# How the residual stream reaches the output y: direct stores from the half-row SBUF buffers in place of DRAM-to-DRAM copies, with their semaphores and waits

A Trainium2 kernel in raw Bass, reviewed for correctness before it was run.

## The reference

~~~python
import jax, jax.numpy as jnp
from jax import lax
import numpy as np
D_MODEL = 1024
BATCH = 1
SEQ = 512
DEPTH = 1
DEC_BATCH = 8
DEC_SEQ = 4
PAST_LEN = 2048
PAGE_SIZE = 128
HEAD_DIM = 64
N_Q_HEADS = 16
N_KV_HEADS = 2
GQA_GROUP = N_Q_HEADS // N_KV_HEADS
WINDOW = 128
ROPE_THETA = 10000.0
POOL_WIDTH = D_MODEL
POOL_WINDOWS = (2, 4, 8, 16)
N_POOL_GROUPS = len(POOL_WINDOWS)
POOL_GROUP_WIDTH = POOL_WIDTH // N_POOL_GROUPS
POOL_STATE_LEN = max(POOL_WINDOWS) - 1
N_EXPERT_GROUPS = 4
EXPERTS_PER_GROUP = 8
N_EXPERTS = N_EXPERT_GROUPS * EXPERTS_PER_GROUP
TOP_K_INNER = 2
D_EXPERT = 512
MOE_BLOCK = 128
RMS_EPS = 1e-6
Q_W = N_Q_HEADS * HEAD_DIM
KV_W = N_KV_HEADS * HEAD_DIM
OFF_K = Q_W
OFF_V = OFF_K + KV_W
OFF_U = OFF_V + KV_W
OFF_GA = OFF_U + POOL_WIDTH
OFF_GP = OFF_GA + D_MODEL
IN_W = OFF_GP + D_MODEL
kernel_name = 'hybrid_swa_sink_pool_hmoe_step'
def rms_norm(x, g):
    xf = x.astype(jnp.float32)
    y = xf * lax.rsqrt(jnp.mean(xf * xf, axis=-1, keepdims=True) + RMS_EPS)
    return (y * g.astype(jnp.float32)).astype(x.dtype)
def rope(x, pos):
    half = HEAD_DIM // 2
    inv = ROPE_THETA ** (-jnp.arange(half, dtype=jnp.float32) * (2.0 / HEAD_DIM))
    ang = pos.astype(jnp.float32)[:, None] * inv[None, :]
    cos = jnp.cos(ang)[None, :, None, :]
    sin = jnp.sin(ang)[None, :, None, :]
    xf = x.astype(jnp.float32)
    x1, x2 = xf[..., :half], xf[..., half:]
    return jnp.concatenate([x1 * cos - x2 * sin, x2 * cos + x1 * sin], axis=-1).astype(x.dtype)
def sink_window_attention(q, k, v, q_pos, k_pos, sinks):
    s = jnp.einsum('bnqhgd,bnkhd->bnhgqk', q.astype(jnp.float32), k.astype(jnp.float32)) * (HEAD_DIM ** -0.5)
    rel = q_pos[:, :, None] - k_pos[:, None, :]
    mask = (rel >= 0) & (rel < WINDOW) & (k_pos[:, None, :] >= 0)
    s = jnp.where(mask[None, :, None, None], s, -jnp.inf)
    sink = sinks.astype(jnp.float32).reshape(N_KV_HEADS, GQA_GROUP)[None, None, :, :, None, None]
    m = jnp.maximum(jnp.max(s, axis=-1, keepdims=True), sink)
    p = jnp.exp(s - m)
    denom = jnp.sum(p, axis=-1, keepdims=True) + jnp.exp(sink - m)
    return jnp.einsum('bnhgqk,bnkhd->bnqhgd', p / denom, v.astype(jnp.float32))
def multiscale_pool(ext, first_pos, n_out):
    B, R, _ = ext.shape
    e = ext.astype(jnp.float32).reshape(B, R, N_POOL_GROUPS, POOL_GROUP_WIDTH)
    csum = jnp.concatenate([jnp.zeros_like(e[:, :1]), jnp.cumsum(e, axis=1)], axis=1)
    rows = jnp.arange(R - n_out, R, dtype=jnp.int32)
    pos = first_pos + rows
    means = []
    for g, w in enumerate(POOL_WINDOWS):
        lo = jnp.maximum(rows + 1 - w, 0)
        c = csum[:, :, g]
        window_sum = c[:, R - n_out + 1:] - jnp.take(c, lo, axis=1)
        count = jnp.minimum(w, pos + 1).astype(jnp.float32)
        means.append(window_sum / count[None, :, None])
    return jnp.stack(means, axis=2) - e[:, R - n_out:]
def hier_moe(h, w_route_group, b_route_group, w_route_expert, b_route_expert, w_gate, w_up, w_down):
    N, D = h.shape
    hf = h.astype(jnp.float32)
    g_prob = jax.nn.softmax(hf @ w_route_group.astype(jnp.float32) + b_route_group.astype(jnp.float32), axis=-1)
    g_w, g_idx = lax.top_k(g_prob, 1)
    e_logits = (hf @ w_route_expert.astype(jnp.float32) + b_route_expert.astype(jnp.float32)).reshape(N, N_EXPERT_GROUPS, EXPERTS_PER_GROUP)
    e_logits = e_logits[jnp.arange(N), g_idx[:, 0]]
    top_l, top_i = lax.top_k(e_logits, TOP_K_INNER)
    comb = g_w * jax.nn.softmax(top_l, axis=-1)
    eid = g_idx * EXPERTS_PER_GROUP + top_i
    A = N * TOP_K_INNER
    flat_e = eid.reshape(A)
    flat_tok = jnp.arange(A, dtype=jnp.int32) // TOP_K_INNER
    flat_w = comb.reshape(A)
    order = jnp.argsort(flat_e)
    se, stok, sw = flat_e[order], flat_tok[order], flat_w[order]
    counts = jnp.bincount(flat_e, length=N_EXPERTS)
    starts = jnp.cumsum(counts) - counts
    pcounts = (counts + MOE_BLOCK - 1) // MOE_BLOCK * MOE_BLOCK
    pends = jnp.cumsum(pcounts)
    pstarts = pends - pcounts
    dest = pstarts[se] + jnp.arange(A, dtype=jnp.int32) - starts[se]
    n_blocks = -(-(A + N_EXPERTS * (MOE_BLOCK - 1)) // MOE_BLOCK)
    xp = jnp.zeros((n_blocks * MOE_BLOCK, D), h.dtype).at[dest].set(h[stok])
    block_e = jnp.minimum(jnp.searchsorted(pends, jnp.arange(n_blocks, dtype=jnp.int32) * MOE_BLOCK, side='right'), N_EXPERTS - 1)
    def expert_block(args):
        xb, e = args
        return (jax.nn.silu(xb @ w_gate[e]) * (xb @ w_up[e])) @ w_down[e]
    yp = lax.map(expert_block, (xp.reshape(n_blocks, MOE_BLOCK, D), block_e)).reshape(n_blocks * MOE_BLOCK, D)
    out = jnp.zeros((N, D), jnp.float32).at[stok].add(yp[dest].astype(jnp.float32) * sw[:, None])
    return out.astype(h.dtype)
def decoder_layer(x, start, past_k, past_v, past_u, w):
    B, S, _ = x.shape
    pos = start + jnp.arange(S, dtype=jnp.int32)
    h = rms_norm(x, w['norm_mix_g'])
    z = h @ w['w_in']
    q = z[..., :OFF_K].reshape(B, S, N_Q_HEADS, HEAD_DIM)
    k = z[..., OFF_K:OFF_V].reshape(B, S, N_KV_HEADS, HEAD_DIM)
    v = z[..., OFF_V:OFF_U].reshape(B, S, N_KV_HEADS, HEAD_DIM)
    u = z[..., OFF_U:OFF_GA]
    ga = z[..., OFF_GA:OFF_GP]
    gp = z[..., OFF_GP:]
    q = rope(rms_norm(q, w['q_norm_g']), pos)
    k = rope(rms_norm(k, w['k_norm_g']), pos)
    if past_k is None:
        nb = S // WINDOW
        qb = q.reshape(B, nb, WINDOW, N_KV_HEADS, GQA_GROUP, HEAD_DIM)
        kb = k.reshape(B, nb, WINDOW, N_KV_HEADS, HEAD_DIM)
        vb = v.reshape(B, nb, WINDOW, N_KV_HEADS, HEAD_DIM)
        shift = lambda t: jnp.concatenate([jnp.zeros_like(t[:, :1]), t[:, :-1]], axis=1)
        k_band = jnp.concatenate([shift(kb), kb], axis=2)
        v_band = jnp.concatenate([shift(vb), vb], axis=2)
        q_pos = pos.reshape(nb, WINDOW)
        k_pos = jnp.concatenate([q_pos - WINDOW, q_pos], axis=1)
        new_k, new_v = k[:, -WINDOW:], v[:, -WINDOW:]
        ext, first = u, start
        new_u = u[:, -POOL_STATE_LEN:]
    else:
        k_all = jnp.concatenate([past_k.astype(k.dtype), k], axis=1)
        v_all = jnp.concatenate([past_v.astype(v.dtype), v], axis=1)
        qb = q.reshape(B, 1, S, N_KV_HEADS, GQA_GROUP, HEAD_DIM)
        k_band, v_band = k_all[:, None], v_all[:, None]
        q_pos = pos[None]
        k_pos = jnp.concatenate([start - WINDOW + jnp.arange(WINDOW, dtype=jnp.int32), pos])[None]
        new_k, new_v = k_all[:, -WINDOW:], v_all[:, -WINDOW:]
        ext = jnp.concatenate([past_u.astype(u.dtype), u], axis=1)
        first = start - POOL_STATE_LEN
        new_u = ext[:, -POOL_STATE_LEN:]
    attn = sink_window_attention(qb, k_band, v_band, q_pos, k_pos, w['attn_sinks']).reshape(B, S, Q_W).astype(x.dtype)
    pooled = multiscale_pool(ext, first, S)
    pooled = jnp.einsum('bsgc,gcd->bsgd', pooled, w['pool_mix_w'].astype(jnp.float32)).reshape(B, S, POOL_WIDTH)
    pooled = (pooled * w['pool_scale'].astype(jnp.float32)).astype(x.dtype)
    merged = jax.nn.sigmoid(ga) * (attn @ w['w_attn_branch']) + jax.nn.sigmoid(gp) * (pooled @ w['w_pool_branch'])
    x = x + merged @ w['w_out']
    hn = rms_norm(x, w['norm_ffn_g']).reshape(B * S, D_MODEL)
    x = x + hier_moe(hn, w['w_route_group'], w['b_route_group'], w['w_route_expert'], w['b_route_expert'],
                     w['w_expert_gate'], w['w_expert_up'], w['w_expert_down']).reshape(B, S, D_MODEL)
    return x, new_k, new_v, new_u
def setup_inputs(seed: int = 0) -> dict:
    key = jax.random.key(seed)
    ks = jax.random.split(key, 24)
    L = DEPTH
    C = POOL_GROUP_WIDTH
    nrm = lambda k, shape, scale: jax.random.normal(k, shape, jnp.float32) * scale
    return {
        'x_prompt': nrm(ks[0], (BATCH, SEQ, D_MODEL), 1.0),
        'x_sample': nrm(ks[1], (DEC_BATCH, DEC_SEQ, D_MODEL), 1.0),
        'cache_k': nrm(ks[2], (L, DEC_BATCH, WINDOW, N_KV_HEADS, HEAD_DIM), 1.0),
        'cache_v': nrm(ks[3], (L, DEC_BATCH, WINDOW, N_KV_HEADS, HEAD_DIM), 1.0),
        'state_pool': nrm(ks[4], (L, DEC_BATCH, POOL_STATE_LEN, POOL_WIDTH), 1.0),
        'norm_mix_g': 1.0 + nrm(ks[5], (L, D_MODEL), 0.05),
        'w_in': nrm(ks[6], (L, D_MODEL, IN_W), D_MODEL ** -0.5),
        'q_norm_g': 1.0 + nrm(ks[7], (L, HEAD_DIM), 0.05),
        'k_norm_g': 1.0 + nrm(ks[8], (L, HEAD_DIM), 0.05),
        'attn_sinks': nrm(ks[9], (L, N_Q_HEADS), 1.0),
        'w_attn_branch': nrm(ks[10], (L, Q_W, D_MODEL), Q_W ** -0.5),
        'pool_mix_w': nrm(ks[11], (L, N_POOL_GROUPS, C, C), C ** -0.5),
        'pool_scale': 1.0 + nrm(ks[12], (L, POOL_WIDTH), 0.1),
        'w_pool_branch': nrm(ks[13], (L, POOL_WIDTH, D_MODEL), POOL_WIDTH ** -0.5),
        'w_out': nrm(ks[14], (L, D_MODEL, D_MODEL), D_MODEL ** -0.5),
        'norm_ffn_g': 1.0 + nrm(ks[15], (L, D_MODEL), 0.05),
        'w_route_group': nrm(ks[16], (L, D_MODEL, N_EXPERT_GROUPS), D_MODEL ** -0.5),
        'b_route_group': nrm(ks[17], (L, N_EXPERT_GROUPS), 0.01),
        'w_route_expert': nrm(ks[18], (L, D_MODEL, N_EXPERTS), D_MODEL ** -0.5),
        'b_route_expert': nrm(ks[19], (L, N_EXPERTS), 0.01),
        'w_expert_gate': nrm(ks[20], (L, N_EXPERTS, D_MODEL, D_EXPERT), D_MODEL ** -0.5),
        'w_expert_up': nrm(ks[21], (L, N_EXPERTS, D_MODEL, D_EXPERT), D_MODEL ** -0.5),
        'w_expert_down': nrm(ks[22], (L, N_EXPERTS, D_EXPERT, D_MODEL), D_EXPERT ** -0.5),
    }
def reference(x_prompt, x_sample, cache_k, cache_v, state_pool, norm_mix_g, w_in, q_norm_g, k_norm_g,
              attn_sinks, w_attn_branch, pool_mix_w, pool_scale, w_pool_branch, w_out, norm_ffn_g,
              w_route_group, b_route_group, w_route_expert, b_route_expert, w_expert_gate, w_expert_up,
              w_expert_down):
    xp, xs = x_prompt, x_sample
    kp, vp, up, ksl, vsl, usl = [], [], [], [], [], []
    for l in range(DEPTH):
        w = dict(norm_mix_g=norm_mix_g[l], w_in=w_in[l], q_norm_g=q_norm_g[l], k_norm_g=k_norm_g[l],
                 attn_sinks=attn_sinks[l], w_attn_branch=w_attn_branch[l], pool_mix_w=pool_mix_w[l],
                 pool_scale=pool_scale[l], w_pool_branch=w_pool_branch[l], w_out=w_out[l],
                 norm_ffn_g=norm_ffn_g[l], w_route_group=w_route_group[l], b_route_group=b_route_group[l],
                 w_route_expert=w_route_expert[l], b_route_expert=b_route_expert[l],
                 w_expert_gate=w_expert_gate[l], w_expert_up=w_expert_up[l], w_expert_down=w_expert_down[l])
        xp, nk, nv, nu = decoder_layer(xp, 0, None, None, None, w)
        kp.append(nk); vp.append(nv); up.append(nu)
        xs, nk, nv, nu = decoder_layer(xs, PAST_LEN, cache_k[l], cache_v[l], state_pool[l], w)
        ksl.append(nk); vsl.append(nv); usl.append(nu)
    return (xp, xs, jnp.stack(kp), jnp.stack(vp), jnp.stack(up), jnp.stack(ksl), jnp.stack(vsl), jnp.stack(usl))
_drawn_inputs = setup_inputs
def setup_inputs(seed=0):
    import zlib
    import numpy as np
    out = dict(_drawn_inputs(seed))
    spreads = {}
    factors = {'q_norm_g': 3.873, 'attn_sinks': 4.606, 'b_route_group': 6.363, 'b_route_expert': 5.149}
    for name, (base, spread) in spreads.items():
        noise = np.random.default_rng([zlib.crc32(name.encode()), seed]).standard_normal(out[name].shape)
        drawn = base * np.exp(spread * noise) if base else spread * noise
        out[name] = __import__('jax').numpy.asarray(drawn.astype(out[name].dtype))
    for name, factor in factors.items():
        out[name] = (out[name] * factor).astype(out[name].dtype)
    return out
~~~

## The kernel before

This version passed the check below.

Parts that the change does not touch are left out, as marked.

~~~python
from contextlib import ExitStack
import numpy as np
import concourse.bass as bass
from concourse import mybir
ALU = mybir.AluOpType
ACT = mybir.ActivationFunctionType
AX_X = mybir.AxisListType.X
F32 = mybir.dt.float32
BF16 = mybir.dt.bfloat16
U32 = mybir.dt.uint32
I32 = mybir.dt.int32
P = 128
D = 1024
KD = D // P
SEQ = 512
DEC_B, DEC_S = 8, 4
DEC = DEC_B * DEC_S
T = SEQ + DEC
NT = 5
ROWS = [P, P, P, P, DEC]
HALF = T // 2
PAST_LEN = 2048
HD = 64
NKV, NI = 2, 8
NH = NKV * NI
WIN = 128
POOL_W = (2, 4, 8, 16)
PAST_U = 15
KV_OFF, U_OFF, GA_OFF, GP_OFF = 1024, 1280, 2304, 3328
EPS = 1e-6
NG, EG = 4, 8
NE = NG * EG
DE = 512
JX, JH = D // P, DE // P
C = 64
ROWS_SORTED = 2 * T
NOV = (ROWS_SORTED - 1) // C
NOBODY = 1024
N_CHUNK = 11
UNROLL = 10
MASKED = -1.0e30
NEVER = -3.0e38
ORDER = [4, 0, 1, 2, 3]
UP = 16
USEG = UP + DEC_S
UW = UP + SEQ + DEC_B * USEG
CONST = {}
# ... lines 48 to 53 left out
NCONST = _at
NFIRST = CONST["dec_mask"][0]
def constants():
# ... lines 57 to 60 left out
    put("ident", np.eye(P))
    m = np.full((P, 4, 160), MASKED, np.float32)
    for row in range(P):
        bb, s = row // 64, row % DEC_S
        for g in range(4):
            m[row, g, s + 1:128] = 0
            first = 128 + (2 * g + bb) * DEC_S
            m[row, g, first:first + s + 1] = 0
    put("dec_mask", m.reshape(P, -1))
# ... lines 70 to 95 left out
def build(nc, a, o):
    with ExitStack() as ctx:
        def sb(name, shape, dt=F32):
            return ctx.enter_context(nc.sbuf_tensor(name, shape, dt))
        def sem(name):
            return ctx.enter_context(nc.semaphore(name))
# ... lines 102 to 117 left out
        ARENA = 50688
# ... lines 119 to 138 left out
        RING_W = 32704
# ... lines 140 to 151 left out
        q_decT = area(47360, DEC_B, NI, DEC_S)
        u_decT = area(47616, KD, DEC)
        x_cols = [area(19584 + t * D, KD, ROWS[t]) for t in range(NT)]
        x_first = [area(27200 + t * D, D) for t in range(NT)]
# ... lines 156 to 163 left out
        q_rows = [area(25472 + s * 512, 512) for s in range(3)]
        kcT = area(7616, DEC_B, P + DEC)
        vc_rows = area(8896, DEC_B, P)
        probs = [area(at, 2048) for at in (11968, 23936)]
        probsT = [area(at, 512) for at in (14016, 14528, 25984, 26496)]
        d_probs = area(11968, 4, 256)
        w_out = [area(4096 * c, KD, 512) for c in range(2)]
        x_dec = const[:, CONST["cos"][0]:CONST["cos"][0] + D]
        x_halves = [area(at, 512) for at in (13888, 14400, 48256, 48768)]
        pick = area(12288, 2, NT, 3, NE)
        hit = area(13248, 2, NT, C)
        w_route = area(14912, KD, NG + NE)
        SCRATCH, SCRATCH_END = 50304, 50656
        x2T = [area(49280 + 512 * c, 4, P) for c in range(2)]
        dec_x2T = area(49280, KD, DEC)
        CHUNK_AT = [8192] + [19584 + 4096 * c for c in range(7)] + [0, 4096, 15488]
        EARLY = 8
# ... lines 181 to 199 left out
        ps = ctx.enter_context(nc.psum_tensor("ps", [P, 8, 512], F32))
# ... lines 201 to 205 left out
        x2_rows = nc.dram_tensor("x2_rows", (T, D), F32, kind="Internal").ap()
# ... lines 207 to 265 left out
        inv_ready = sem("inv_ready")
        pT_ready = sem("pT_ready")
        pT_taken = [sem("pT_taken_dve"), sem("pT_taken_act")]
        o_ready = sem("o_ready")
        o_taken = sem("o_taken")
        mix_ready = sem("mix_ready")
        mix_taken = sem("mix_taken")
        wo_in = sem("wo_in")
        out_ready = sem("out_ready")
        x2_ready = sem("x2_ready")
        ssq2_ready = sem("ssq2_ready")
        half_ms_ready = sem("half_ms_ready")
        first_logits = sem("first_logits")
        rstd2_ready = sem("rstd2_ready")
        turned = sem("turned")
        x2T_taken = sem("x2T_taken")
        x2T_last = sem("x2T_last")
        route_scaled = sem("route_scaled")
        rank_ready = sem("rank_ready")
        logits_taken = sem("logits_taken")
        root2_ready = sem("root2_ready")
        logit_ready = sem("logit_ready")
        gexp_ready = sem("gexp_ready")
        choice_ready = sem("choice_ready")
        count_ready = sem("count_ready")
        hit_ready = sem("hit_ready")
        list_ready = sem("list_ready")
        weights_listed = sem("weights_listed")
        rows_listed = sem("rows_listed")
        dec_out_rows = sem("dec_out_rows")
        half_rows = [sem(f"half_rows{b}") for b in range(4)]
        last_rows = sem("last_rows")
        item_ready = sem("item_ready")
        chunk_in = [sem(f"chunk_in{s}") for s in range(N_CHUNK)]
        x_full = [sem(f"x_full{s}") for s in range(2)]
        item_own = sem("item_own")
        xe_ready = sem("xe_ready")
        xe_taken = sem("xe_taken")
        ga_used = sem("ga_used")
        gu_ready = sem("gu_ready")
        silu_ready = sem("silu_ready")
        hid_ready = sem("hid_ready")
        hidT_ready = sem("hidT_ready")
        hidT_taken = sem("hidT_taken")
        dn_ready = sem("dn_ready")
        y_taken = [sem("y_taken_dve"), sem("y_taken_act")]
        y_out = [sem(f"y_out{s}") for s in range(2)]
        passed_pe, passed_pool, passed_sp, passed_dve, passed_act = (sem(f"passed_{e}") for e in ("pe", "pool", "sp", "dve", "act"))
        kv_out = sem("kv_out")
        nu_out = sem("nu_out")
        y_start = [sem(f"y_start{n}") for n in range(4)]
        N_CONST = 6
        STEPS = (NE - 2) // UNROLL
        def slot(n, *shape):
            return area(w_slot[n % 2], *shape)
        N_UNIT = 20
        U, GA, GP, POOL, ATTN = range(5)
        BANKS = [(7, 6), (0, 1), (2, 3), (4, 5)]
        def kind(n):
            return n // 4
        def tiles_of(n):
            return 2 * (n % 4), 2 * (n % 4) + 1
        def pair_of(n):
            return max(n - 8, 0) % 4
        def banks(n):
            return BANKS[pair_of(n)]
        def before_it(n):
            return n - 1 if n <= 8 else n - 4 if n >= 12 else None
        def parts_of(n):
            return (h_parts, h_parts, h_parts, mixed_parts, attn_parts)[kind(n)]
        MIX_ENTRY = 8
        def entry(n):
            return n if n < MIX_ENTRY else n + 1
        def entry_slot(e):
            return (e + 2) % 4
        def entry_landed(e):
            return 16 * (e // 4 + 1)
        def entry_words(e):
            return RING_W + 2048 * entry_slot(e)
        def blocks(n):
            at = entry_words(entry(n))
            return {c: area(at + 512 * j, 4, P) for j, c in enumerate(("11", "12", "21", "22"))}
        product_order = [(n, q) for n in range(9) for q in "1267534"] + [(9, q) for q in "12675"] \
            + [(n - j, q) for n in range(10, N_UNIT) for j, q in ((0, "1"), (0, "2"), (1, "3"), (1, "4"), (0, "6"), (0, "7"), (0, "5"))] \
            + [(N_UNIT - 1, "3"), (N_UNIT - 1, "4")]
        done = {nq: i + 1 for i, nq in enumerate(product_order)}
        def unit_in(i):
            return None if i == 7 else i + 1 if i < 7 else 8
        tile_of = [0, 1, 2, 3, 4] + 2 * [4, 0, 1, 2, 3]
        DECODE = 4
        N_GROUP = 9
        def group(i):
            n = i if i < DECODE else i - 1
            b, g = n // 2, n % 2
            return b, g, (P if b == 0 else 2 * P), ([0] if b == 0 else [b - 1, b])
        halves = [1 if i == DECODE else 2 for i in range(N_GROUP)]
        first_half = [sum(halves[:i]) for i in range(N_GROUP + 1)]
        turns = [(i, v, kb) for i in range(N_GROUP)
                 for v, kb in ([(None, 0), (None, 1)] if i == DECODE else
                               [(v, kb) for v in range(NKV) for kb in range(len(group(i)[3]))])]
        first_turn = [next(k for k, turn in enumerate(turns) if turn[0] == i) for i in range(N_GROUP)] + [len(turns)]
        POOL_BLOCKS = {0: (0, 1), 1: (2,), 2: (3,), 3: (4, 5), 4: (6,), 5: (7,)}
# ... lines 368 to 391 left out
        def out_bank(h):
            return h % 4
        def x_half(h):
            return x_halves[(h - 1) % 4]
        def half_cols(v, h):
            j, c = half_of(h)
            t = ORDER[j]
            return v[t * P:(t + 1) * P, c * 512:(c + 1) * 512]
        LAST = 2 * NT - 2
# ... lines 401 to 415 left out
        def _(sp):
# ... lines 417 to 432 left out
            sp.dma_start(slot(1, KD, NKV, 256), a["w_q"][0]).then_inc(w_full[1], 16)
            sp.dma_start(x_first[3], a["x"][3 * P:SEQ, :]).then_inc(x_in[3], 16)
            for q in range(4):
                sp.dma_start(x_first[4][DEC * q:DEC * (q + 1), :], a["x"][SEQ:, :]).then_inc(x_in[4], 16)
            sp.dma_start(const[:, NFIRST:], a["const"][:, NFIRST:]).then_inc(const_in, 16)
            sp.dma_start(p_scale[:], a["p_scale"]).then_inc(const_in, 16)
            sp.dma_start(sinks[:].rearrange("p v i -> p (v i)"), a["sinks"].partition_broadcast(P)).then_inc(const_in, 16)
            sp.dma_start(dec_sink[:, 0:1], a["dec_sinks"]).then_inc(const_in, 16)
            sp.dma_start(r_bias[:, 0:NG], a["b_group"].partition_broadcast(P)).then_inc(const_in, 16)
            sp.dma_start(r_bias[:, NG:], a["b_expert"].partition_broadcast(P)).then_inc(const_in, 16)
            sp.wait_ge(w_used, 1)
            sp.dma_start(slot(2, KD, NKV, 256), a["w_q"][1]).then_inc(w_full[0], 16)
            def load_entry(e):
                words = area(entry_words(e), 2048)
                src = a["w_mix"] if e == MIX_ENTRY else a["w_pair"][e if e < MIX_ENTRY else e - 1]
                sp.dma_start(words, src).then_inc(w_in[entry_slot(e)], 16)
            sp.wait_ge(ssq_ready, NT)
            sp.dma_start(uT[:, :, UP + SEQ:], a["state_T"]).then_inc(state_in, 16)
            sp.wait_ge(w_used, 2)
            load_entry(0)
            load_entry(1)
            sp.wait_ge(w_used, 3)
            load_entry(2)
            load_entry(3)
            sp.dma_start(kcT[:, :, 0:P], a["cache_kT"]).then_inc(cache_in, 16)
            sp.dma_start(vc_rows, a["cache_v"].rearrange("b w c -> w b c")).then_inc(cache_in, 16)
            for e in range(4, N_UNIT + 1):
                if e - 4 == MIX_ENTRY:
                    sp.wait_ge(mix_ready, 2 * KD)
                else:
                    n = e - 4 if e - 4 < MIX_ENTRY else e - 5
                    sp.wait_ge(prod_ready, done[(n, "4")])
                load_entry(e)
            sp.wait_ge(unit_merged, 4)
            sp.wait_ge(kv_out, 16 * 6)
            sp.wait_ge(nu_out, 16 * 3)
            for kk in range(2):
                sp.dma_start(w_out[kk], a["w_out"][kk]).then_inc(wo_in, 16)
            sp.dma_start(w_route[:, :, 0:NG], k_major(a["w_group"])).then_inc(route_in, 16)
            sp.dma_start(w_route[:, :, NG:], k_major(a["w_expert"])).then_inc(route_in, 16)
            sp.dma_start(g_ffn[:], a["g_ffn"]).then_inc(gffn_in, 16)
            sp.dma_start(x_dec[0:DEC, :], a["x"][SEQ:, :]).then_inc(x_dec_in, 16)
            for h in range(1, 5):
                sp.dma_start(x_half(h), half_cols(a["x"], h)).then_inc(half_in[(h - 1) % 4], 16)
            def load_chunk(n):
                part, e = chunk_of[n]
                if part < 2:
                    sp.dma_start(w_up(n), a["w_gu"][expert_at(e), part]).then_inc(chunk_in[n % N_CHUNK], 16)
                else:
                    sp.dma_start(w_down(n), a["w_ed"][expert_at(e)]).then_inc(chunk_in[n % N_CHUNK], 16)
            load_chunk(0)
            sp.wait_ge(unit_merged, 8)
            for n in range(1, EARLY):
                load_chunk(n)
            sp.wait_ge(out_ready, half_no(NT - 1, 0) + 1)
            load_chunk(EARLY)
            for bb in range(4):
                sp.wait_ge(half_rows[bb], 32 if bb < 3 else 16)
            sp.wait_ge(dec_out_rows, 16)
            full = ORDER[NT - 1] * P
            sp.dma_start(o["y"][SEQ:, :], x2_rows[SEQ:, :]).then_inc(y_start[0], 16)
            sp.dma_start(o["y"][0:SEQ, 0:512], x2_rows[0:SEQ, 0:512]).then_inc(y_start[1], 16)
            sp.dma_start(o["y"][0:full, 512:], x2_rows[0:full, 512:]).then_inc(y_start[2], 16)
            sp.wait_ge(out_ready, LAST + 1)
            load_chunk(EARLY + 1)
            sp.wait_ge(x2_ready, LAST + 1)
            sp.dma_start(half_cols(x2_rows, LAST), x_half(LAST)).then_inc(last_rows, 16)
            sp.wait_ge(last_rows, 16)
            sp.dma_start(o["y"][full:SEQ, 512:], x2_rows[full:SEQ, 512:]).then_inc(y_start[3], 16)
            sp.wait_ge(x_full[0], 16)
            load_chunk(EARLY + 2)
            for n in range(N_CHUNK, 3 * NE):
                part, e = chunk_of[n - N_CHUNK]
                sp.wait_ge((ga_used, gu_ready, dn_ready)[part], e + 1)
                load_chunk(n)
            sp.wait_ge(item_ready, 1)
            sp.wait_ge(dn_ready, NE)
            n_item = sp.value_load(n_item_i[0:1, 0:1], min_val=0, max_val=NOV)
            with sp.If(n_item > 0):
                with sp.Fori(0, n_item) as i:
                    expert = sp.value_load(item_i[0:1, bass.ds(i, 1)], min_val=0, max_val=NE - 1)
                    for h in range(2):
                        sp.dma_start(w_up(h), a["w_gu"][bass.ds(expert, 1), h].squeeze(0)).then_inc(chunk_in[h], 16)
                    sp.dma_start(w_down(2), a["w_ed"][bass.ds(expert, 1)].squeeze(0)).then_inc(chunk_in[2], 16)
                    sp.wait_ge(y_out[0], i * 16 + 16 * (NE // 2 + 1))
                    sp.sem_inc(passed_sp, 1)
            for s in range(2):
                sp.wait_ge(y_out[s], 16 * (NE // 2))
        @block.gpsimd
        def _(pool):
            pool.memset(eps[:], EPS).then_inc(zeros_set, 1)
            pool.wait_ge(zeros_set, 1)
            pool.memset(ones_f, 1.0).then_inc(ones_set, 1)
            pool.wait_ge(ones_set, 1)
            for q in range(1, 4):
                pool.wait_ge(zeros_set, q)
                pool.memset(v_rows[32 * q:32 * q + 32, 4, :], 0.0).then_inc(zeros_set, 1)
            pool.wait_ge(zeros_set, 4)
            pool.wait_ge(z_ready, NT)
            pool.dma_start(o["ks"][:, 0:WIN - DEC_S, :], a["cache_k"][:, DEC_S:, :]).then_inc(kv_out, 16)
            pool.dma_start(o["vs"][:, 0:WIN - DEC_S, :], a["cache_v"][:, DEC_S:, :]).then_inc(kv_out, 16)
            pool.dma_start(o["us"], a["state"][:, DEC_S:, :]).then_inc(nu_out, 16)
            pool.wait_ge(rot_ready, NT)
            pool.wait_ge(z_taken, NT)
            pool.dma_start(o["kp"], k_rows[:, 3, :]).then_inc(kv_out, 16)
            pool.dma_start(o["vp"], v_rows[:, 3, :]).then_inc(kv_out, 16)
            pool.dma_start(o["ks"][:, WIN - DEC_S:, :], k_rows[0:DEC, 4, :]).then_inc(kv_out, 16)
            pool.dma_start(o["vs"][:, WIN - DEC_S:, :], v_rows[0:DEC, 4, :]).then_inc(kv_out, 16)
            pool.wait_ge(ssq_ready, NT)
            pool.memset(uT[:, :, 0:UP], 0.0).then_inc(zeros_set, 1)
            pool.wait_ge(c12_act, 4)
            pool.wait_ge(c21_taken, 4)
            pool.dma_start(o["up_T"], uT[:, :, UP + SEQ - UP:UP + SEQ]).then_inc(nu_out, 16)
            pool.tensor_copy(split(u_decT.rearrange("p k n -> p (k n)"), (KD, DEC_B, DEC_S)),
                             uT[:, :, UP + SEQ:].rearrange("p k (b u) -> p k b u", b=DEC_B)[:, :, :, UP:]).then_inc(u_dec_copied, 1)
            pool.wait_ge(u_dec_copied, 1)
            pool.dma_start(o["us_T"], u_decT).then_inc(nu_out, 16)
            pool.wait_ge(x2_ready, 1)
            pool.dma_start(x2_rows[SEQ:, :], x_dec[0:DEC, :]).then_inc(dec_out_rows, 16)
            for h in range(1, LAST):
                pool.wait_ge(x2_ready, h + 1)
                pool.dma_start(half_cols(x2_rows, h), x_half(h)).then_inc(half_rows[(h - 1) % 4], 16)
                if 1 < h < 6:
                    pool.wait_ge(half_rows[(h - 2) % 4], 16)
                    pool.wait_ge(turned, h)
                    pool.wait_ge(ssq2_ready, h)
                    pool.dma_start(x_half(h + 3), half_cols(a["x"], h + 3)).then_inc(half_again[(h + 2) % 4], 16)
            def gather_x(index, s):
                pool.indirect_dma_start(
                    out=x_rows[s][0:C, :], out_offset=None, in_=x2_rows,
                    in_offset=bass.IndirectOffsetOnAxis(ap=index, axis=0),
                    bounds_check=T - 1, oob_is_err=False).then_inc(x_full[s], 16)
            def add_y(index, s):
                pool.indirect_dma_start(
                    out=o["y"], out_offset=bass.IndirectOffsetOnAxis(ap=index, axis=0),
                    in_=y_rows[s][0:C, :], in_offset=None, compute_op=ALU.add,
                    bounds_check=T - 1, oob_is_err=False).then_inc(y_out[s], 16)
            pool.wait_ge(dec_out_rows, 16)
            for bb in range(4):
                pool.wait_ge(half_rows[bb], 32 if bb < 3 else 16)
            pool.wait_ge(last_rows, 16)
            pool.wait_ge(rows_listed, 1)
            for e in range(2):
                gather_x(list_i[:, e:e + 1], e)
            for e in range(2, NE + 4):
                if e < NE:
                    pool.wait_ge(xe_ready, e - 1)
                    gather_x(list_i[:, e:e + 1], e % 2)
                if e == 4:
                    for n in range(4):
                        pool.wait_ge(y_start[n], 16)
                if e >= 4:
                    for q in range(2):
                        pool.wait_ge(y_taken[q], e - 3)
                    add_y(list_i[:, e - 4:e - 3], e % 2)
            pool.wait_ge(item_ready, 1)
            n_item = pool.value_load(n_item_i[0:1, 0:1], min_val=0, max_val=NOV)
            with pool.If(n_item > 0):
                pool.wait_ge(y_out[1], 16 * (NE // 2))
                with pool.Fori(0, n_item) as i:
                    pool.wait_ge(rows_listed, i + 2)
                    pool.sem_inc(passed_pool, 1)
                    pool.wait_ge(y_out[0], i * 16 + 16 * (NE // 2))
                    pool.sem_inc(passed_pool, 1)
                    gather_x(item_list_i[:, :], 0)
                    for q in range(2):
                        pool.wait_ge(y_taken[q], i + (NE + 1))
                        pool.sem_inc(passed_pool, 1)
                    add_y(item_list_i[:, :], 0)
        @block.scalar
        def _(act):
            def copy(out, in_):
                return act.activation(out, in_, ACT.Copy)
            act.wait_ge(zeros_set, 1)
            def root(t):
                act.wait_ge(x_in[t], 16 if t < NT - 1 else 64)
                act.activation(x_sq, x_first[t], ACT.Square, accum_out=stat[:, 0, t:t + 1]).then_inc(ssq_ready, 1)
                act.wait_ge(ssq_ready, t + 1)
                act.activation(stat[:, 1, t:t + 1], stat[:, 0, t:t + 1], ACT.Sqrt, bias=eps[:], scale=1.0 / D)\
                   .then_inc(root_ready, 1)
            for t in range(3):
                root(t)
            for n in range(3 * NT):
                u, t = n // NT, tile_of[n]
                r, s, bank = ROWS[t], n % 2, 4 + n % 4
                w = P if u == 0 else 512
                if n in (3, 4):
                    root(n)
                act.wait_ge(z_ready, n + 1)
                act.wait_ge(rstd_ready, min(n + 1, NT))
                above(act, rot_ready, n - 1)
                parts = 1 if t < NT - 1 else 2 if u == 0 else 4
                m = w // parts
                for q in range(parts):
                    ins = act.activation(z_sq[s][0:r, q * m:(q + 1) * m], ps[q * r:(q + 1) * r, bank, 0:m], ACT.Square,
                                         scale=stat[q * r:(q + 1) * r, 2, t:t + 1])
                ins.then_inc(z_sq_ready, 1)
                if u == 0 and t < NT - 1:
                    act.activation(v_rows[:, t, :], ps[:, bank, P:2 * P], ACT.Copy, scale=stat[:, 2, t:t + 1])
                elif u == 0:
                    act.wait_ge(zeros_set, 4)
# ... lines 634 to 657 left out
            def take_c12(n):
                m, bank = tiles_of(n)[0], banks(n)[0]
                act.wait_ge(prod_ready, done[(n, "3")])
                if kind(n) == U:
                    if n == 0:
                        act.wait_ge(state_in, 16)
                    copy(uT[:, m, UP + HALF:UP + SEQ], ps[:, bank, 0:SEQ - HALF])
                    copy(split(uT[:, m, UP + SEQ:], (DEC_B, USEG))[:, :, UP:],
                         split(ps[:, bank, SEQ - HALF:HALF], (DEC_B, DEC_S))).then_inc(c12_act, 1)
                    return
                if kind(n) == GA:
# ... lines 669 to 698 left out
            def take_heads(i):
                act.wait_ge(o_ready, i + 1)
                if i == DECODE:
                    out = attnT[:, :, SEQ:].rearrange("p i (b s) -> p b i s", s=DEC_S)
                    copy(out, split(ps[:, 5, 0:256], (DEC_B, NI, DEC_S))).then_inc(o_taken, 1)
                    return
# ... lines 705 to 777 left out
            def square(h):
                j, c = half_of(h)
                t = ORDER[j]
                act.wait_ge(x2_ready, h + 1)
                if h == 0:
                    act.activation(ps[0:DEC, 0, :], x_dec[0:DEC, 0:512], ACT.Square, accum_out=ssq[0:DEC, 0, t:t + 1])\
                       .then_inc(act_own, 1)
                    act.wait_ge(act_own, 1)
                    ins = act.activation(ps[0:DEC, 0, :], x_dec[0:DEC, 512:], ACT.Square, accum_out=ssq[0:DEC, 1, t:t + 1])
                else:
                    ins = act.activation(ps[:, out_bank(h), :], x_half(h), ACT.Square, accum_out=ssq[:, c, t:t + 1])
                ins.then_inc(ssq2_ready, 1)
            def root2(j):
                t = ORDER[j]
                r = ROWS[t]
                act.wait_ge(ssq2_ready, last_half(j) + 1)
# ... lines 794 to 796 left out
            def take_turned(h):
                act.wait_ge(turned, h + 1)
                above(act, logit_ready, h - 1)
                if h == 0:
                    copy(dec_x2T, split(ps[:, 4, 0:KD * DEC], (KD, DEC))).then_inc(x2T_taken, 1)
                    return
                copy(x2T[(h - 1) % 2], split(ps[:, 4, :], (4, P))).then_inc(x2T_taken, 1)
            square(0)
            root2(0)
            take_turned(0)
            for h in range(1, LAST + 1):
                square(h)
                if h >= NT:
                    root2(h - NT + 1)
                if h < LAST:
                    take_turned(h)
            act.wait_ge(choice_ready, NT)
# ... lines 814 to 847 left out
        def _(dve):
# ... lines 849 to 1005 left out
            def take_c22(n):
# ... lines 1007 to 1010 left out
                if kind(n) == U:
                    if n == 0:
                        dve.wait_ge(state_in, 16)
                    tt(uT[:, m, UP + HALF:UP + SEQ], xx[:, 0:SEQ - HALF], y[:, 0:SEQ - HALF], ALU.add)
                    tt(split(uT[:, m, UP + SEQ:], (DEC_B, USEG))[:, :, UP:], split(xx[:, SEQ - HALF:], (DEC_B, DEC_S)),
                       split(y[:, SEQ - HALF:], (DEC_B, DEC_S)), ALU.add).then_inc(c22_taken, 1)
                elif kind(n) == GA:
                    tt(uT[:, m, HALF:T], xx, y, ALU.add).then_inc(c22_taken, 1)
# ... lines 1019 to 1051 left out
            def pool_block(m):
# ... lines 1053 to 1067 left out
                out = pooledT[:, m, :]
                link(stt(out[:, 0:SEQ], src[:, UP:UP + SEQ], 1.0 / width, u[:, UP:UP + SEQ], ALU.mult, ALU.subtract))
                dec_sum, dec_u = (split(v[:, UP + SEQ:], (DEC_B, USEG))[:, :, UP:] for v in (src, u))
                stt(split(out[:, SEQ:], (DEC_B, DEC_S)), dec_sum, 1.0 / width, dec_u, ALU.mult, ALU.subtract)
                link(tt(out[:, 0:16], src[:, UP:UP + 16], cc("inv_count", 4, 16)[:, g, :], ALU.mult))
                tt(out[:, 0:16], out[:, 0:16], u[:, UP:UP + 16], ALU.subtract).then_inc(pooled_ready, 1)
# ... lines 1074 to 1112 left out
            dve.wait_ge(rotT_taken, NT)
            dve.tensor_copy(kcT[:, :, P:], kT[:, SEQ:].unsqueeze(1).to_broadcast((P, DEC_B, DEC))).then_inc(own_keys, 1)
            dve.wait_ge(state_in, 16)
            dve.wait_ge(zeros_set, 5)
# ... lines 1117 to 1158 left out
            def add_out(j, c):
                t = ORDER[j]
                r, h = ROWS[t], half_no(j, c)
                dve.wait_ge(out_ready, h + 1)
                if h == 0:
                    dve.wait_ge(x_dec_in, 16)
                    for q, cols in enumerate(slice(at, at + D // 4) for at in range(0, D, D // 4)):
                        ins = tt(x_dec[0:r, cols], ps[DEC * q:DEC * (q + 1), 0, 0:D // 4], x_dec[0:r, cols], ALU.add)
                else:
                    dve.wait_ge((half_in if h < 5 else half_again)[(h - 1) % 4], 16)
                    ins = tt(x_half(h), ps[:, out_bank(h), :], x_half(h), ALU.add)
                ins.then_inc(x2_ready, 1)
            def half_mean(j):
                t = ORDER[j]
                r = ROWS[t]
                dve.wait_ge(ssq2_ready, half_no(j, 0) + 1)
                ts(half_ms[0:r, t:t + 1], ssq[0:r, 0, t:t + 1], 1.0 / D, EPS, ALU.mult, ALU.add).then_inc(half_ms_ready, 1)
            def inverse2(j):
                t = ORDER[j]
                r = ROWS[t]
                dve.wait_ge(root2_ready, j + 1)
                dve.reciprocal(stat[0:r, 2, t:t + 1], stat[0:r, 1, t:t + 1]).then_inc(rstd2_ready, 1)
            def choice(j):
                t = ORDER[j]
                r = ROWS[t]
                lg, g_t, pen, allow, e_t = (v[0:r] for v in (logits, g_tmp, g_pen, allowed, e_tmp))
# ... lines 1185 to 1217 left out
            def hits(j):
                t = ORDER[j]
                r = ROWS[t]
                dve.wait_ge(rank_ready, j + 1)
# ... lines 1222 to 1363 left out
            N_ITEM = 13
# ... lines 1365 to 1373 left out
        def _(pe):
# ... lines 1375 to 1388 left out
            def quarters_product(bank, tokens, w, n):
                for k in range(KD):
                    for q in range(4):
                        ins = mm(ps[DEC * q:DEC * (q + 1), bank, 0:n], tokens[:, k, SEQ:], w[:, k, q * n:(q + 1) * n],
                                 start=k == 0, stop=k == KD - 1)
                return ins
# ... lines 1395 to 1424 left out
            FACTORS = {"1": ("11", "11"), "2": ("12", "21"), "6": (1, "t2"), "7": (2, "t3"), "5": (0, "t1"),
# ... lines 1426 to 1483 left out
            def scores(i):
# ... lines 1485 to 1487 left out
                if i == DECODE:
                    pe.wait_ge(cache_in, 32)
                    pe.wait_ge(own_keys, 1)
                    for v in range(NKV):
                        rows = slice(64 * v, 64 * v + 64)
                        for g in range(4):
                            for bb in range(2):
                                b, p = 2 * g + bb, 32 * (2 * bb + v)
                                q = q_decT[rows, b, :, :].rearrange("p i s -> p (i s)")
                                ins = mm(ps[p:p + 32, g, 0:P + DEC], q, kcT[rows, b, :], start=True, stop=True)
                    ins.then_inc(s_ready, 1)
                    return
# ... lines 1500 to 1520 left out
            def mixed_values(i):
                above(pe, o_taken, i)
                if i == DECODE:
                    for g in range(4):
# ... lines 1525 to 1527 left out
                        for v in range(NKV):
                            rows = slice(64 * v, 64 * v + 64)
                            mm(split(ps[rows, 5, 64 * g:64 * g + 64], (2, 32)), v_rows[:, 4, rows],
                               split(fresh, (2, 64))[:, :, 32 * v:32 * v + 32], start=True, stop=False)
                            for bb in range(2):
                                b, at = 2 * g + bb, 32 * (2 * bb + v)
                                ins = mm(ps[rows, 5, 32 * b:32 * b + 32], vc_rows[:, b, rows], cached[:, at:at + 32],
                                         start=False, stop=bb == 1)
                    ins.then_inc(o_ready, 1)
                    return
# ... lines 1538 to 1591 left out
            def dec_out():
                for k in range(KD):
                    if k == KD - 2:
                        pe.wait_ge(unit_merged, 8)
                    for q in range(4):
                        ins = mm(ps[DEC * q:DEC * (q + 1), 0, 0:D // 4], merged[:, k, SEQ:], w_out[q // 2][:, k, q % 2 * 256:(q % 2 + 1) * 256],
                                 start=k == 0, stop=k == KD - 1)
                ins.then_inc(out_ready, 1)
            def half_out(h, ks):
                j, c = half_of(h)
                t = ORDER[j]
                if ks[0] == 0:
                    above(pe, ssq2_ready, h - 3)
# ... lines 1605 to 1609 left out
            def turn(h):
                pe.wait_ge(x2_ready, h + 1)
                above(pe, x2T_taken, h)
                if h == 0:
                    for k in range(KD):
                        ins = transpose(ps[:, 4, k * DEC:(k + 1) * DEC], x_dec[0:DEC, k * P:(k + 1) * P], ident[0:DEC, 0:DEC])
                else:
                    for k in range(4):
                        ins = transpose(ps[:, 4, k * P:(k + 1) * P], x_half(h)[:, k * P:(k + 1) * P], ident)
                ins.then_inc(turned, 1)
            def route(h):
# ... lines 1621 to 1626 left out
                j, c = half_of(h)
                t = ORDER[j]
                above(pe, logits_taken, j if c == 1 else 1)
                if h >= NT:
# ... lines 1631 to 1638 left out
            def tile_ranks(j):
                t = ORDER[j]
                above(pe, hit_ready, j)
                for i in range(j):
                    mm(ps[0:ROWS[t], 7, t * NE:(t + 1) * NE], ones_bf[0:ROWS[ORDER[i]], 0:ROWS[t]],
                       one_hot_bf[0:ROWS[ORDER[i]], ORDER[i], :], start=i == 0, stop=False)
                pe.wait_ge(choice_ready, j + 1)
                mm(ps[0:ROWS[t], 7, t * NE:(t + 1) * NE], before_bf[0:ROWS[t], 0:ROWS[t]], one_hot_bf[0:ROWS[t], t, :],
                   start=j == 0, stop=True).then_inc(rank_ready, 1)
            def tile_list(j):
                t = ORDER[j]
                r = ROWS[t]
                pe.wait_ge(hit_ready, j + 1)
# ... lines 1652 to 1690 left out
            def before_transposing(sem, value):
                pe.wait_ge(sem, value)
                pe.sem_inc(passed_pe, 1)
            def turn_x(e, s, full):
                before_transposing(x_full[s], full)
                rows, own = split(x_rows[s], (JX, P)), slice(64 * s, 64 * s + C)
                for j in range(JX):
# ... lines 1698 to 1752 left out
def kernel(x_prompt, x_sample, cache_k, cache_v, state_pool, norm_mix_g, w_in, q_norm_g, k_norm_g, attn_sinks,
# ... lines 1754 to 1762 left out
    arrays = {
        "x": np.concatenate([f(x_prompt).reshape(SEQ, D), f(x_sample).reshape(DEC, D)]),
        "cache_k": f(cache_k).reshape(DEC_B, WIN, P), "cache_v": f(cache_v).reshape(DEC_B, WIN, P),
        "cache_kT": f(cache_k).reshape(DEC_B, WIN, P).transpose(2, 0, 1),
# ... lines 1767 to 1769 left out
        "x_T": f(x_prompt).reshape(NT - 1, P, KD, P).transpose(0, 3, 2, 1),
        "xd_T": f(x_sample).reshape(DEC, KD, P).transpose(2, 1, 0),
        "g_mix": f(norm_mix_g).reshape(KD, P).T, "w_kv": w_cols[:, :, KV_OFF:U_OFF],
        "w_q": w_cols[:, :, 0:KV_OFF].reshape(P, KD, NKV, 2, 256).transpose(3, 0, 1, 2, 4),
# ... lines 1774 to 1776 left out
        "dec_sinks": np.tile(np.repeat(f(attn_sinks)[0], DEC_S), 2).reshape(P, 1),
# ... lines 1778 to 1786 left out
    outs = {"y": (T, D), "kp": (WIN, P), "vp": (WIN, P), "up_T": (P, KD, UP),
            "ks": (DEC_B, WIN, P), "vs": (DEC_B, WIN, P), "us": (DEC_B, PAST_U - DEC_S, D), "us_T": (P, KD, DEC)}
    nc = bacc.Bacc("TRN2", target_bir_lowering=False, num_devices=1)
    a, o = {}, {}
    for name, v in arrays.items():
        arrays[name] = v = np.ascontiguousarray(v)
        a[name] = nc.dram_tensor(f"in_{name}", v.shape, mybir.dt.from_np(v.dtype), kind="ExternalInput").ap()
    for name, shape in outs.items():
        o[name] = nc.dram_tensor(f"out_{name}", shape, F32, kind="ExternalOutput").ap()
# ... lines 1796 to 1801 left out
    us = np.concatenate([got["us"], us_new], axis=1)
    return (got["y"][:SEQ].reshape(1, SEQ, D), got["y"][SEQ:T].reshape(DEC_B, DEC_S, D),
            got["kp"].reshape(kv), got["vp"].reshape(kv), up.reshape(1, 1, PAST_U, D),
            got["ks"].reshape(kv), got["vs"].reshape(kv), us.reshape(1, DEC_B, PAST_U, D))
~~~

## The change

The output `y` has to hold the residual rows before the expert results are added to it. The earlier version copied `x2_rows` to `y` from DRAM to DRAM on SP, each copy once its rows had landed. This version stores each half straight from its SBUF buffer to `y`, next to the store to `x2_rows`, and drops the late copies and SP's waits. New semaphores `y_half`, `y_dec` and `y_last` guard the reloading of the half buffers and the first scatter-add.

~~~diff
--- before.py
+++ after.py
@@ -312,9 +312,11 @@
         y_out = [sem(f"y_out{s}") for s in range(2)]
         passed_pe, passed_pool, passed_sp, passed_dve, passed_act = (sem(f"passed_{e}") for e in ("pe", "pool", "sp", "dve", "act"))
         kv_out = sem("kv_out")
         nu_out = sem("nu_out")
-        y_start = [sem(f"y_start{n}") for n in range(4)]
+        y_half = [sem(f"y_half{b}") for b in range(4)]
+        y_dec = sem("y_dec")
+        y_last = sem("y_last")
         N_CONST = 6
         STEPS = (NE - 2) // UNROLL
         def slot(n, *shape):
             return area(w_slot[n % 2], *shape)
@@ -485,21 +487,13 @@
             for n in range(1, EARLY):
                 load_chunk(n)
             sp.wait_ge(out_ready, half_no(NT - 1, 0) + 1)
             load_chunk(EARLY)
-            for bb in range(4):
-                sp.wait_ge(half_rows[bb], 32 if bb < 3 else 16)
-            sp.wait_ge(dec_out_rows, 16)
-            full = ORDER[NT - 1] * P
-            sp.dma_start(o["y"][SEQ:, :], x2_rows[SEQ:, :]).then_inc(y_start[0], 16)
-            sp.dma_start(o["y"][0:SEQ, 0:512], x2_rows[0:SEQ, 0:512]).then_inc(y_start[1], 16)
-            sp.dma_start(o["y"][0:full, 512:], x2_rows[0:full, 512:]).then_inc(y_start[2], 16)
             sp.wait_ge(out_ready, LAST + 1)
             load_chunk(EARLY + 1)
             sp.wait_ge(x2_ready, LAST + 1)
             sp.dma_start(half_cols(x2_rows, LAST), x_half(LAST)).then_inc(last_rows, 16)
-            sp.wait_ge(last_rows, 16)
-            sp.dma_start(o["y"][full:SEQ, 512:], x2_rows[full:SEQ, 512:]).then_inc(y_start[3], 16)
+            sp.dma_start(half_cols(o["y"], LAST), x_half(LAST)).then_inc(y_last, 16)
             sp.wait_ge(x_full[0], 16)
             load_chunk(EARLY + 2)
             for n in range(N_CHUNK, 3 * NE):
                 part, e = chunk_of[n - N_CHUNK]
@@ -548,13 +542,16 @@
             pool.wait_ge(u_dec_copied, 1)
             pool.dma_start(o["us_T"], u_decT).then_inc(nu_out, 16)
             pool.wait_ge(x2_ready, 1)
             pool.dma_start(x2_rows[SEQ:, :], x_dec[0:DEC, :]).then_inc(dec_out_rows, 16)
+            pool.dma_start(o["y"][SEQ:, :], x_dec[0:DEC, :]).then_inc(y_dec, 16)
             for h in range(1, LAST):
                 pool.wait_ge(x2_ready, h + 1)
                 pool.dma_start(half_cols(x2_rows, h), x_half(h)).then_inc(half_rows[(h - 1) % 4], 16)
+                pool.dma_start(half_cols(o["y"], h), x_half(h)).then_inc(y_half[(h - 1) % 4], 16)
                 if 1 < h < 6:
                     pool.wait_ge(half_rows[(h - 2) % 4], 16)
+                    pool.wait_ge(y_half[(h - 2) % 4], 16)
                     pool.wait_ge(turned, h)
                     pool.wait_ge(ssq2_ready, h)
                     pool.dma_start(x_half(h + 3), half_cols(a["x"], h + 3)).then_inc(half_again[(h + 2) % 4], 16)
             def gather_x(index, s):
@@ -578,10 +575,12 @@
                 if e < NE:
                     pool.wait_ge(xe_ready, e - 1)
                     gather_x(list_i[:, e:e + 1], e % 2)
                 if e == 4:
-                    for n in range(4):
-                        pool.wait_ge(y_start[n], 16)
+                    pool.wait_ge(y_dec, 16)
+                    pool.wait_ge(y_last, 16)
+                    for bb in range(4):
+                        pool.wait_ge(y_half[bb], 32 if bb < 3 else 16)
                 if e >= 4:
                     for q in range(2):
                         pool.wait_ge(y_taken[q], e - 3)
                     add_y(list_i[:, e - 4:e - 3], e % 2)
~~~

## The check

The check is the build for the chip, then a run in the instruction-level simulator with its race detector on. The run must end, and the outputs must be finite and agree with the reference within bounds. The ways it can end:

A. it passes
B. a data race: two accesses to the same memory (SBUF, PSUM or DRAM) that nothing orders, a PSUM bank conflict among them
C. a semaphore race: a wait that different increments can meet, or an increment or clear that is not ordered with a wait and can change what the wait sees
D. deadlock or hang: instructions wait on each other for ever, whether the build finds the cycle, the simulator stops, or the run times out
E. NaN or inf turns up in an output or on the way
F. wrong values: finite, but they differ from the reference by more than the check allows
G. a read of memory that was never written or still holds another tile's data, or an access out of bounds
H. the build refuses the kernel: no space, an operand or instruction that the hardware rules do not allow, or a check of the builder such as low-precision accumulation
I. the chip stops the program with an error

## The review, before the run

**Counts.** `LAST` is 8. Pool issues `y_half[(h - 1) % 4]` for h = 1..7, so slots 0 to 2 reach 32 and slot 3 reaches 16. This matches `32 if bb < 3 else 16`. `y_dec` and `y_last` reach 16 once each. The mid-loop wait at h asks for 16 on the slot of half h-1. The second increment of that slot is issued by Pool only later (h = 5, 6, 7), so no wait can be met by the wrong DMA.

**Reload of the half buffers.** Half h+3 goes into the buffer of half h-1. Pool now waits `half_rows`, `y_half`, `turned` and `ssq2_ready` for that half before issuing the load. Safe.

**DRAM y.** The stores cover the decode rows and all eight halves, each once. All six new semaphores are awaited at `e == 4`, before the first `add_y`. Safe.

**DRAM x2_rows.** `gather_x` still waits `dec_out_rows`, all `half_rows` and `last_rows`. Safe.

**Removed SP waits.** Chunk `EARLY` was already ahead of them. Chunk `EARLY + 1` goes to 4096, `w_out[1]`, guarded by `out_ready`. Chunk `EARLY + 2` waits `x_full[0]`. Nothing leaned on the removed waits. There is no cycle: the new stores stand behind waits that were already there and behind `y_half` waits, which ask only for stores that Pool issued earlier.

**Last use of the SBUF source buffers.** This place deserves the least trust. The final stores of halves 5 to 8 read `x_halves` at 13888, 14400, 48256 and 48768, 512 words each. Their completion is awaited only at `e == 4`. By then Pool has issued gathers 0 to 4, and `xe_ready` has reached 3, so the expert phase is already writing its own buffers.

The definitions of `x_rows` and `y_rows` are not shown, but space can be counted:
- The eleven chunks of 4096 words at `CHUNK_AT` fill 0..12288 and 15488..48256.
- `ARENA` is 50688, so the expert phase has 12288..15488 (3200 words) and 48256..50688 (2432 words), 5632 in all.
- Two `x_rows` and two `y_rows` of 1024 fp32 words need 4096 if each has words of its own. Transposed tokens and hidden rows come on top.
- Without `x_halves`, 3584 words remain, broken into 1600, 576 and 1408. Only two contiguous 1024-word buffers fit there.
- Of the roughly 208 KiB (53248 words) usable per partition, 2560 words lie outside the arena. `const` and the small tensors take much of that.

So expert buffers likely lie over the half buffers. 48256 + 2 * 1024 is exactly `SCRATCH`, which suggests a pair of row buffers there, the first covering halves 7 and 8.

In the earlier version this reuse was ordered. The only late DMA readers of `x_half` were the stores on `half_rows` and `last_rows`, and Pool waited for both before gather 0. Now each buffer has a second reader. For half 8 it is `sp.dma_start(half_cols(o["y"], LAST), x_half(LAST)).then_inc(y_last, 16)`. Gather 0 waits `last_rows`, which says nothing about `y_last`, even though SP issued both. The Trainium skill's DMA page says DMAs on one queue are not ordered by issue and only the full completion count shows that a transfer has ended.

If a `y_rows` slot or the transposed tokens overlap the buffer of half 8, the result is the same. The first writes follow from gather 0 and `dn_ready`, and nothing in that chain waits for the store signalled by `y_last`. Pool's wait at `e == 4` comes too late to order any of them.

In time, the 256 KiB store probably ends well before routing finishes, so values would likely be right. A detector working from semaphores still sees a DMA read and a later write of the same SBUF words with no order between them. Moving the six waits ahead of gather 0 would close it.

**Other risks.** Two semaphores more than before is unlikely to reach the limit. Shapes and dtypes of the new DMAs match the existing `x2_rows` stores. Numerics are unchanged.

Chances: A 10, B 82, C 2, D 1, E 0.5, F 2, G 1, H 1, I 0.5.

Forecast: B.

## The result

The version failed with a data race.

~~~text
RaceCondition: Single-core race (core 0)
WRITE(arena) without proper synchronization with prior op READ(arena) that updates y_half2 to 32, but this WRITE only waited on y_half2 >= 16. Both are SDMA packets (numbered per (queue, engine) ring, over the whole run, in the order their producers registered them): prior is packets on SWDGE queue 0 (qPoolDynamic) engines 0,1,2,3,4,5,6,7,8,9,10,11,12,13,14,15 (#28 on engine 0); current is packets on SWDGE queue 0 (qPoolDynamic) engines 0,1,2,3,4,5,6,7,8,9,10,11,12,13,14,15 (#29 on engine 0): the two DMAs spray these bytes over their engines differently (or the simulator does not know which en [cut]
Prior Instruction I-457 :  PL DMACopy out=[dt.float32@out_y_set+262656:[[1024, 128], [1, 512]]] in=[dt.float32@arena_set+48256:[[50688, 128], [1, 512]]] queue=qPoolDynamic mode=Copy oob_is_err=True cce_op=AluOpType.bypass single_packet=False ant_dge_precooked=False  update:S[y_half2]+=16
Current Instruction I-467 :  PL DMACopy out=[dt.float32@arena_set+48256:[[50688, 64], [1, 1024]]] in=[dt.float32@x2_rows_set:[[1024, 544], [1, 1024]], dt.uint32@list_i_set:[[32, 64], [1, 1]], R[Pool_val_543_465]] queue=qPoolDynamic mode=Copy oob_is_err=False cce_op=AluOpType.bypass single_packet=False ant_dge_precooked=False  update:S[x_full0]+=16
~~~

## The repair

A later version passed the same check. Against the failing version:

~~~diff
--- before.py
+++ after.py
@@ -562,30 +562,29 @@
             def add_y(index, s):
                 pool.indirect_dma_start(
                     out=o["y"], out_offset=bass.IndirectOffsetOnAxis(ap=index, axis=0),
                     in_=y_rows[s][0:C, :], in_offset=None, compute_op=ALU.add,
                     bounds_check=T - 1, oob_is_err=False).then_inc(y_out[s], 16)
             pool.wait_ge(dec_out_rows, 16)
             for bb in range(4):
                 pool.wait_ge(half_rows[bb], 32 if bb < 3 else 16)
             pool.wait_ge(last_rows, 16)
+            pool.wait_ge(y_dec, 16)
+            pool.wait_ge(y_last, 16)
+            for bb in range(4):
+                pool.wait_ge(y_half[bb], 32 if bb < 3 else 16)
             pool.wait_ge(rows_listed, 1)
             for e in range(2):
                 gather_x(list_i[:, e:e + 1], e)
             for e in range(2, NE + 4):
                 if e < NE:
                     pool.wait_ge(xe_ready, e - 1)
                     gather_x(list_i[:, e:e + 1], e % 2)
-                if e == 4:
-                    pool.wait_ge(y_dec, 16)
-                    pool.wait_ge(y_last, 16)
-                    for bb in range(4):
-                        pool.wait_ge(y_half[bb], 32 if bb < 3 else 16)
                 if e >= 4:
                     for q in range(2):
                         pool.wait_ge(y_taken[q], e - 3)
                     add_y(list_i[:, e - 4:e - 3], e % 2)
             pool.wait_ge(item_ready, 1)
             n_item = pool.value_load(n_item_i[0:1, 0:1], min_val=0, max_val=NOV)
             with pool.If(n_item > 0):
                 pool.wait_ge(y_out[1], 16 * (NE // 2))
                 with pool.Fori(0, n_item) as i:
~~~

## Which parts matter

Each of these was run through the same check:

- only the part of the repair at lines 571 to 571 (from `pool.wait_ge(rows_listed, 1)`) of the failing version: passed the check
- only the part of the repair at lines 578 to 582 (from `if e == 4:`) of the failing version: failed with a data race, as before

## Why

**The fault.** The change gave each half buffer a second DMA reader. `pool.dma_start(half_cols(o["y"], h), x_half(h)).then_inc(y_half[(h - 1) % 4], 16)` reads the same SBUF words as the older store to `x2_rows`. Of the stores, the waits placed just ahead of the first gather still named only the older ones: `dec_out_rows`, `half_rows` and `last_rows`. Apart from `y_half[3]`, the new semaphores were awaited at their full counts only under `if e == 4:`. That place protects the scatter-add into `y`, not the buffer that the store reads.

**The arithmetic of the message.**
- The prior instruction is a store from arena word 48256 that takes `y_half2` to 32. Slot 2 belongs to h = 3 and h = 7, so its second increment belongs to h = 7. `x_half(7)` is `x_halves[2]`, which is `area(48256, 512)`. The output offset 262656 is row 256, column 512, the right half of tile 2.
- The current instruction writes 1024 words on 64 partitions at 48256 from `x2_rows`, with indices from the start of `list_i` and an update of `x_full0`. That is `gather_x(list_i[:, e:e + 1], e)` at e = 0, so `x_rows[0]` covers words 48256 to 49280.
- "only waited on y_half2 >= 16" is the mid-loop wait `pool.wait_ge(y_half[(h - 2) % 4], 16)` at h = 4. It covers the store of half 3, not that of half 7.

Pool therefore issues the store of half 7 and later gather 0 over its source, with no wait for the store's completion. Both run on the Pool queue, but the tool says that they spray the bytes over their engines differently, or that the simulator lacks some knowledge about this (the message is cut there). It does not let queue order stand in for the semaphore.

The same gather also covers 48768, the source of half 8, whose `y` store is signalled by `y_last`. By the code that pair is equally unordered. The run stopped at the first report, so this second pair is not shown.

**The repair.** The six added waits stand before `pool.wait_ge(rows_listed, 1)` and so before gather 0. The part holding them passes alone. They are a real cure: the gather is issued only after each `y` store has reached its full count. They also still order the stores before every `add_y`, since Pool meets them earlier in its own program.

Deleting the `if e == 4:` block has nothing to do with the cure. Alone it fails as before. With the added waits in place the block only repeats waits that are already met.

**What is not settled.** By the code, gather 0 itself needs `y_half[2]` at 32 and `y_last` at 16. `y_half[3]` reaches only 16 and was awaited at h = 5. A repair with only those two moved up is not run. The printed code does not show which expert buffers lie over 13888 and 14400, the buffers of halves 5 and 6. No run shows wrong values in `y`.

## On a chip

It could do harm: if gather 0 wrote into the buffer while the store of half 7 or half 8 was still reading it, words of other tokens' rows could land in `y` as residual values, with nothing in the code to stop it. The Trainium skill's page "DMA: Bandwidth & Descriptors" states that nothing orders DMAs across the 16 engines, and that the full completion count is what shows a transfer has landed. Gather 0 also waits for `rows_listed`, so the store may well end first in practice; no chip run is shown.

## The review in hindsight

The forecast of B was right, and the cause and the cure were named before the run. The deciding step was to treat the new stores as readers of SBUF as well as writers of `y`, and to ask what follows them over the same words. With `x_rows` not visible, the review counted the arena. It found that two row buffers and two result buffers, if each had words of its own, could not fit clear of `x_halves`, and that 48256 plus two rows of 1024 words ends exactly at `SCRATCH`. The tool places `x_rows[0]` at 48256, as that guess suggested. The remark, "Moving the six waits ahead of gather 0 would close it", is the part of the repair that passes alone.

One small difference remains. The worked example was half 8 and `y_last`, while the tool reported half 7 and `y_half2` at 16 of 32. The review had noted that "The mid-loop wait at h asks for 16 on the slot of half h-1". It used this line to rule out a semaphore race. It covered half 7 too, by saying of the final stores of halves 5 to 8 that "Their completion is awaited only at `e == 4`", but it did not spell out the 16 against 32 on slot 2.

## What to carry to other kernels

When a change adds a second DMA that reads a buffer, find every later writer of those words and check that it waits for the new reader as well as the old one. A wait placed to protect the destination of a copy may come too late to protect its source. Where one semaphore counts two uses of a slot, compare the count awaited before the reuse with the count after the last use; here it was 16 against 32. Sharing a queue does not replace the completion wait where the two DMAs spray the shared bytes over their engines differently.
